# A change to a kernel

A Trainium2 kernel in Tile. Each change is traced through the code before it is run; then its result is given, and at the end why.

## The inputs

From the reference program:

~~~python
D_MODEL = 2048
BATCH = 1
SEQ = 256
DEPTH = 2
A_HEADS = 8
A_HEAD_DIM = 128
A_ROT_DIM = A_HEAD_DIM // 4
IDX_HEADS = 16
IDX_DIM = 64
IDX_ROT_DIM = IDX_DIM // 4
TOPK_MAX = 256
MLA_HEADS = 8
MLA_NOPE = 128
MLA_ROPE = 64
MLA_V = 128
Q_LORA = 512
KV_LORA = 256
FFN_DIM = -(-8 * D_MODEL // (3 * 256)) * 256
ROPE_THETA = 500000.0
MLA_ROPE_THETA = 10000.0
ALPHA = (2 * DEPTH) ** 0.25
BETA = (8 * DEPTH) ** -0.25
LN_EPS = 1e-5
RMS_EPS = 1e-6
Q_BLOCK = 128
SPARSE_Q_BLOCK = 64
A_WIDTH = A_HEADS * A_HEAD_DIM
IN_SIZES = (A_WIDTH, A_WIDTH, A_WIDTH, IDX_HEADS * IDX_DIM, IDX_HEADS, IDX_DIM, Q_LORA, KV_LORA, MLA_ROPE)
IN_COLS = sum(IN_SIZES)
kernel_name = "hybrid_dsa_mla_deepnorm_block"
_drawn_inputs = setup_inputs
def setup_inputs(seed: int = 0) -> dict:
    key = jax.random.key(seed)
    ks = jax.random.split(key, 16)
    f32 = jnp.float32
    nrm = lambda k, shape, scale: jax.random.normal(k, shape, f32) * scale
    mix_width = A_WIDTH + MLA_HEADS * MLA_V
    return {
        "x": jax.random.normal(ks[0], (BATCH, SEQ, D_MODEL), f32),
        "positions": jnp.broadcast_to(jnp.arange(SEQ, dtype=jnp.int32), (BATCH, SEQ)),
        "w_in": nrm(ks[1], (DEPTH, D_MODEL, IN_COLS), D_MODEL ** -0.5),
        "g_cq": 1.0 + nrm(ks[2], (DEPTH, Q_LORA), 0.02),
        "g_ckv": 1.0 + nrm(ks[3], (DEPTH, KV_LORA), 0.02),
        "w_uq": nrm(ks[4], (DEPTH, Q_LORA, MLA_HEADS * (MLA_NOPE + MLA_ROPE)), Q_LORA ** -0.5),
        "w_ukv": nrm(ks[5], (DEPTH, KV_LORA, MLA_HEADS * (MLA_NOPE + MLA_V)), KV_LORA ** -0.5),
        "w_o": nrm(ks[6], (DEPTH, mix_width, D_MODEL), BETA * mix_width ** -0.5),
        "ln1_g": 1.0 + nrm(ks[7], (DEPTH, D_MODEL), 0.02),
        "ln1_b": nrm(ks[8], (DEPTH, D_MODEL), 0.02),
        "w_gate": nrm(ks[9], (DEPTH, D_MODEL, FFN_DIM), D_MODEL ** -0.5),
        "w_up": nrm(ks[10], (DEPTH, D_MODEL, FFN_DIM), D_MODEL ** -0.5),
        "w_down": nrm(ks[11], (DEPTH, FFN_DIM, D_MODEL), BETA * FFN_DIM ** -0.5),
        "ln2_g": 1.0 + nrm(ks[12], (DEPTH, D_MODEL), 0.02),
        "ln2_b": nrm(ks[13], (DEPTH, D_MODEL), 0.02),
    }
def setup_inputs(seed=0):
    import zlib
    import numpy as np
    out = dict(_drawn_inputs(seed))
    spreads = {}
    factors = {'g_cq': 8.0, 'g_ckv': 8.0}
    for name, (base, spread) in spreads.items():
        noise = np.random.default_rng([zlib.crc32(name.encode()), seed]).standard_normal(out[name].shape)
        drawn = base * np.exp(spread * noise) if base else spread * noise
        out[name] = __import__('jax').numpy.asarray(drawn.astype(out[name].dtype))
    for name, factor in factors.items():
        out[name] = (out[name] * factor).astype(out[name].dtype)
    return out
~~~

## The kernel

This version passes the check below. Parts that the changes do not touch are left out, as marked.

~~~python
import math
from contextlib import ExitStack
import numpy as np
import concourse.bass as bass
import concourse.tile as tile
from concourse import mybir
from concourse._compat import with_exitstack
from concourse.masks import make_identity
F32 = mybir.dt.float32
F32R = mybir.dt.float32r
I32 = mybir.dt.int32
AF = mybir.ActivationFunctionType
ALU = mybir.AluOpType
AX = mybir.AxisListType
PSUM = bass.MemoryType.PSUM
P = 128
D = 2048
S = 256
NT = S // P
DEPTH = 2
A_HEADS, A_DIM, A_ROT = 8, 128, 32
I_HEADS, I_DIM, I_ROT = 16, 64, 16
M_HEADS, M_NOPE, M_ROPE, M_V = 8, 128, 64, 128
QL, KVL = 512, 256
FFN = 5632
TOPK = min(256, S // 4)
THETA, M_THETA = 500000.0, 10000.0
ALPHA = (2 * DEPTH) ** 0.25
LN_EPS, RMS_EPS = 1e-5, 1e-6
A_SCALE = A_DIM ** -0.5
M_SCALE = (M_NOPE + M_ROPE) ** -0.5
IW_SCALE = I_HEADS ** -0.5 * I_DIM ** -0.5
BIG = 1e38
MASKED = -3.0e38
TAKEN = -3.4e38
KU = 2
C = 512
NKT = D // P
NFC = FFN // C
RAW = 4
UNITS, MORE = 5, 2
RAWMORE, RAWSUM = 6, 2
HALF = NKT // KU // 2
SOONER = 60
SOON = 200
FIRSTD = 2
T2, T2MORE = 4, 6
ORDER = {1: "NSQS", 5: "SSSS", 7: "SSSS", 9: "SSSS"}
UNIT = {"NSQS": (0, 2, 3, 1), "SSQS": (1, 2, 0, 3), "SSSS": (1, 2, 0, 3)}
ALLFROM = 2
def quads(fc):
    order = ORDER.get(fc, "SSQS")
    return list(zip(order, UNIT[order]))
QI0, TA, QI1, TB, KA0, QA0, VA0, KA1, QA1, VA1 = range(10)
IN_BLOCKS = [(3072, 512), (4096, 512), (3584, 512), (4608, 400), (1024, 512), (0, 512),
             (2048, 512), (1536, 512), (512, 512), (2560, 512)]
def _freqs():
    def f(theta, rot):
        half = rot // 2
        e = np.float32(-2.0) * np.arange(half, dtype=np.float32) / np.float32(rot)
        return [float(v) for v in np.float32(theta) ** e]
    return f(THETA, A_ROT) + f(M_THETA, M_ROPE)
@with_exitstack
def hybrid_trunk(ctx: ExitStack, tc: tile.TileContext, x, xt_in, pos, w_in, g_cq, g_ckv, w_uq,
                 w_ukv, w_o, ln1_g, ln1_b, ln1_T, w_gu, w_down, ln2_g, ln2_b, ln2_T, out):
    nc = tc.nc
    const = ctx.enter_context(tc.tile_pool(name="const", bufs=1))
    sb = ctx.enter_context(tc.tile_pool(name="sb", bufs=1))
    ps = ctx.enter_context(tc.tile_pool(name="ps", bufs=1, space=PSUM))
    hbm = ctx.enter_context(tc.tile_pool(name="hbm", bufs=1, space=bass.MemoryType.DRAM))
    uid = [0]
    def nm(s):
        uid[0] += 1
        return f"{s}{uid[0]}"
    def t8(shape, dt, s):
        return sb.tile(shape, dt, name=nm(s), tag="a8", bufs=10)
    phase = {"name": None, "pool": None, "cm": None, "n": 0}
    def turn(name):
        if phase["cm"] is not None:
            phase["cm"].__exit__(None, None, None)
        phase["cm"] = None
        if name is not None:
            phase["cm"] = tc.tile_pool(name=nm(name), bufs=1)
            phase["pool"] = phase["cm"].__enter__()
        phase["name"] = name
    def pt(shape, dt, s, tag=None, bufs=1):
        assert phase["name"] == "att"
        return phase["pool"].tile(shape, dt, name=nm(s), tag=tag or s, bufs=bufs)
    def t4(shape, dt, s):
        return pt(shape, dt, s, "a4", 8)
    def t2(shape, s, dt=F32):
        if phase["name"] == "att":
            phase["t2"] = phase.get("t2", 0) + 1
            if phase["t2"] * T2MORE % (T2 + T2MORE) < T2MORE:
                return pt(shape, dt, s, "t2", T2MORE)
        return sb.tile(shape, dt, name=nm(s), tag="t2", bufs=T2)
    def small(shape, s, bufs=4):
        return sb.tile(shape, F32, name=nm(s), tag=s, bufs=bufs)
    turns = {}
    def bank(i, s):
        return ps.tile([P, C], F32, name=nm(s), tag=f"b{i}", bufs=1)
    def in_turn(s, first, n):
        turns[s] = turns.get(s, -1) + 1
        return bank(first + turns[s] % n, s)
    def acc():
        return in_turn("acc", 0, 4)
    def trp():
        return in_turn("tr", 4, 2)
    def att():
        return ps.tile([P, 2, C], F32, name=nm("att"), tag="b67", bufs=1)
    mm = nc.tensor.matmul
    def f(ap):
        return ap.bitcast(F32)
    xt = [t8([P, D], F32, "x") for _ in range(NT)]
    def halves():
        return [t8([P, 2, NKT // 2, P], F32R, "xhl") for _ in range(2)]
    xT = [halves() for _ in range(NT)]
    def x_parts(x, k, n):
        ks = slice(k % (NKT // 2), k % (NKT // 2) + n)
        return tuple(x[k // (NKT // 2)][:, i, ks, :] for i in range(2))
    def load_xT(u):
        s = t2([P, NT, KU, P], "xs")
        nc.sync.dma_start(s, xt_in[u])
        for t in range(NT):
            split(*x_parts(xT[t], KU * u, KU), s[:, t])
    def load_x():
        for t in range(NT):
            nc.sync.dma_start(xt[t], x[t * P:(t + 1) * P, :])
    ident = const.tile([P, P], F32, name="ident")
    masks = {}
    mhalf = const.tile([P, 1], F32, name="mhalf")
    make_identity(nc, ident)
    def warm_up(n):
        tps = [acc() for _ in range(4)]
        for i in range(n):
            nc.tensor.transpose(tps[i % 4][:, :P], ident, ident)
    def make_masks():
        cmask, selmask = (pt([P, S], F32, s) for s in ("cmask", "selmask"))
        masks.update(c=cmask, sel=selmask)
        nc.gpsimd.memset(cmask, 0.0)
        nc.gpsimd.affine_select(out=cmask[:, P:], in_=cmask[:, P:], compare_op=ALU.is_ge, fill=MASKED,
                                base=0, pattern=[[-1, P]], channel_multiplier=1)
        nc.vector.tensor_scalar(selmask, cmask, 1.0 / 3.0, -BIG, ALU.mult, ALU.add)
    def causal(m, t):
        return m if t else m[:, P:]
    freqs = _freqs()
    NF = len(freqs)
    cosA = const.tile([P, NT, 16], F32, name="cosA")
    cosM = const.tile([P, NT, 32], F32, name="cosM")
    sinA = const.tile([P, NT, 2, 16], F32, name="sinA")
    sinM = const.tile([P, NT, 2, 32], F32, name="sinM")
    def rope_tables():
        work = t2([P, 9, NF], "rope")
        invf = work[:, 8, :]
        for i, v in enumerate(freqs):
            nc.gpsimd.memset(invf[:, i:i + 1], v)
        pos_i = const.tile([P, NT], I32, name="pos_i")
        with nc.allow_non_contiguous_dma(reason="one position per partition"):
            nc.gpsimd.dma_start(pos_i, pos.rearrange("o (t p) -> p (o t)", p=P))
        pos_f = const.tile([P, NT], F32, name="pos_f")
        nc.vector.tensor_copy(pos_f, pos_i)
        a, ab = work[:, 0:2, :], work[:, 6:8, :]
        for t in range(NT):
            nc.vector.tensor_scalar(a[:, t, :], invf, pos_f[:, t:t + 1], None, ALU.mult)
        af = a.rearrange("p t f -> p (t f)")
        k, kh = (work[:, i:i + 2, :].rearrange("p t f -> p (t f)") for i in (2, 4))
        magic = 1.5 * 2.0 ** 23
        two_pi = 2.0 * math.pi
        parts, rest = [], two_pi
        for bits in (8, 8, 8):
            e = math.floor(math.log2(rest)) + 1 - bits
            c = math.floor(rest / 2.0 ** e) * 2.0 ** e
            parts.append(c)
            rest -= c
        parts.append(float(np.float32(rest)))
        def rounded(dst, src, scale):
            nc.vector.tensor_scalar(dst, src, scale, magic, ALU.mult, ALU.add)
            nc.vector.tensor_scalar(dst, dst, magic, None, ALU.subtract)
        def take(m):
            for c in parts:
                nc.vector.scalar_tensor_tensor(af, m, -c, af, op0=ALU.mult, op1=ALU.add)
        rounded(k, af, 1.0 / two_pi)
        rounded(kh, k, 2.0 ** -11)
        nc.vector.tensor_scalar(kh, kh, 2.0 ** 11, None, ALU.mult)
        nc.vector.tensor_tensor(k, k, kh, op=ALU.subtract)
        for c in parts:
            for m in (kh, k):
                nc.vector.scalar_tensor_tensor(af, m, -c, af, op0=ALU.mult, op1=ALU.add)
# ... lines 189 to 192 left out
        hp = const.tile([P, 1], F32, name="hp")
        nc.vector.memset(hp, math.pi / 2)
        nc.vector.scalar_tensor_tensor(ab.rearrange("p t f -> p (t f)"), af, -1.0, af, op0=ALU.mult, op1=ALU.max)
        for c, s, lo, hi in ((cosA, sinA, 0, 16), (cosM, sinM, 16, 48)):
            nc.scalar.activation(c, ab[:, :, lo:hi], AF.Sin, bias=hp, scale=-1.0)
            nc.scalar.activation(s[:, :, 1, :], a[:, :, lo:hi], AF.Sin)
            nc.vector.tensor_scalar(s[:, :, 0, :], s[:, :, 1, :], -1.0, None, ALU.mult)
    def rope(dst, src, nh, hd, rot, cos, sin):
        half = rot // 2
        s3 = src.rearrange("p (h d) -> p h d", d=hd)
        d3 = dst.rearrange("p (h d) -> p h d", d=hd)
        a = t2([P, nh, 2, half], "ra")
        b = t2([P, nh, 2, half], "rb")
        for j in range(2):
            nc.vector.tensor_tensor(a[:, :, j, :], s3[:, :, j * half:(j + 1) * half],
                                    cos.unsqueeze(1).to_broadcast([P, nh, half]), op=ALU.mult)
            nc.vector.tensor_tensor(b[:, :, j, :], s3[:, :, (1 - j) * half:(2 - j) * half],
                                    sin[:, j, :].unsqueeze(1).to_broadcast([P, nh, half]), op=ALU.mult)
        nc.vector.tensor_tensor(d3[:, :, 0:rot], a.rearrange("p h j k -> p h (j k)"),
                                b.rearrange("p h j k -> p h (j k)"), op=ALU.add)
    tasks, units_gone = [], [0]
    def step(task):
        try:
            task[0] = units_gone[0] + (next(task[1]) or 1)
        except StopIteration:
            tasks.remove(task)
    def tick():
        units_gone[0] += 1
        for task in list(tasks):
            if task in tasks and task[0] <= units_gone[0]:
                step(task)
    def spawn(gen):
        task = [0, gen]
        tasks.append(task)
        step(task)
        return task
    def behind(*before):
        while any(b in tasks for b in before):
            yield 1
    def finish(*ends):
        while any(e in tasks for e in ends):
            for task in list(tasks):
                if any(e in tasks for e in ends):
                    step(task)
    def some(key, have, more):
        if phase["name"] == "more":
            phase[key] = phase.get(key, 0) + 1
            if phase[key] * more % (have + more) < more:
                return phase["pool"], more
        return sb, have
    def load_raw(src, n):
        pool, bufs = some("raw", RAW, RAWMORE)
        raw = pool.tile([P, KU * C], F32, name=nm("raw"), tag="raw", bufs=bufs)
        nc.sync.dma_start(raw[:, :n], src)
        return raw
    def load_sum(a, b):
        raw = phase["pool"].tile([P, KU * C], F32, name=nm("sum"), tag="sum", bufs=RAWSUM)
        nc.gpsimd.dma_start(raw, a)
        nc.gpsimd.dma_start(raw, b, accum_op=ALU.add)
        return raw
    latest = {}
    def not_until_now(*tiles):
        for v in tiles:
            nc.gpsimd.tensor_tensor(v[:, 0:1], mhalf, f(latest["wh"][:, 0:1]), op=ALU.add)
    def parts(raw, n, own=None):
        if own is not None:
            wh, wl = own[:, 0], own[:, 1]
        else:
            pool, bufs = some("n", UNITS, MORE)
            wh = pool.tile([P, KU * C], F32R, name=nm("wh"), tag="wh", bufs=bufs)
            wl = pool.tile([P, KU * C], F32R, name=nm("wl"), tag="wl", bufs=bufs)
        latest["wh"] = wh
        nc.scalar.activation(wh[:, :n], raw[:, :n], AF.Copy)
        nc.vector.tensor_tensor(wl[:, :n], raw[:, :n], f(wh[:, :n]), op=ALU.subtract)
        return wh[:, :n].rearrange("p (k c) -> p k c", k=KU), wl[:, :n].rearrange("p (k c) -> p k c", k=KU)
    def load_unit(src, n):
        return parts(load_raw(src, n), n)
    def proj(units, lhs, n, before=None, split_t=None, banks=None):
        o = [bank(i, "acc") for i in banks] if banks else [acc() for _ in range(NT)]
        loaded = []
        last = len(units) - 1
        def go(t, u):
            (wh, wl), ks = loaded[u], units[u][1]
            for j, k in enumerate(ks):
                h, l = lhs(t, k)
                a, b = wh[:, j, :n], wl[:, j, :n]
                first, final = u == 0 and j == 0, u == last and j == len(ks) - 1
                mm(o[t][:, :n], h, a, start=first, stop=False)
                mm(o[t][:, :n], h, b, start=False, stop=False)
                mm(o[t][:, :n], l, a, start=False, stop=final)
        for u, (src, ks) in enumerate(units):
            if before is not None:
                before(u)
            loaded.append(load_unit(src, src.shape[-1]))
            for t in range(1 if split_t else NT):
                go(t, u)
            tick()
        if split_t:
            split_t()
            for u in range(len(units)):
                go(1, u)
                tick()
        return o
    def transpose4(srcs, psum):
        for i, s in enumerate(srcs):
            nc.tensor.transpose(psum[:, i * P:(i + 1) * P], s, ident)
    def split(hi, lo, src):
        nc.scalar.activation(hi, src, AF.Copy)
        nc.vector.tensor_tensor(lo, src, f(hi), op=ALU.subtract)
    def xlhs(xT):
        return lambda t, k: tuple(m[:, 0, :] for m in x_parts(xT[t], k, 1))
    def moments(y, eps):
        st = small([P, D // C, 6], "bnst")
        for c in range(D // C):
            nc.vector.bn_stats(st[:, c, :], y[:, c * C:(c + 1) * C])
        mv = small([P, 2], "bnmv")
        nc.vector.bn_aggr(mv, st.rearrange("p c s -> p (c s)"))
        rs = small([P, 1], "bnrs")
        ve = small([P, 1], "bnve")
        nc.vector.tensor_scalar(ve, mv[:, 1:2], eps, None, ALU.add)
        nc.gpsimd.tensor_tensor(rs, ve, mhalf, op=ALU.pow)
        return mv[:, 0:1], rs
    def minus_mean(m):
        mu, rs = m
        nb = small([P, 1], "bnnb")
        nc.vector.scalar_tensor_tensor(nb, mu, -1.0, rs, op0=ALU.mult, op1=ALU.mult)
        return nb
    def norm_T(gbT, y, xT, wait, eps):
# ... lines 321 to 327 left out
        for c in range(D // C):
            tp = trp() if c < 2 else pair[:, c - 2, :]
            transpose4([y[:, c * C + i * P:c * C + (i + 1) * P] for i in range(4)], tp)
            v = t2([P, 4, P], "v")
# ... lines 332 to 336 left out
            nc.vector.tensor_copy(hi, v)
            nc.vector.tensor_tensor(lo, v, f(hi), op=ALU.subtract)
            yield 1
    def load_gbT(src):
        gbT = sb.tile([P, 2, NKT], F32, name=nm("gbT"), tag="gbT", bufs=2)
        nc.gpsimd.dma_start(gbT, src)
        return gbT
    def affine(g, b, c):
        sl = slice(c * C, (c + 1) * C)
        gc = t2([P, C], "g")
        nc.gpsimd.dma_start(gc, g[sl].partition_broadcast(P))
        for t in range(NT):
            nc.vector.tensor_tensor(xt[t][:, sl], xt[t][:, sl], gc, op=ALU.mult)
            nc.gpsimd.dma_start(xt[t][:, sl], b[sl].partition_broadcast(P), accum_op=ALU.add)
    def gains():
        g, b, b2 = (t8([P, D], F32, s) for s in ("gall", "ball", "ball"))
        for d, v in ((g, ln2_g), (b, ln2_b), (b2, ln2_b)):
            nc.gpsimd.dma_start(d, v[DEPTH - 1].partition_broadcast(P))
        return g, b, b2
    def norm_out(t, gb, m):
        mu, rs = m
        g, b, b2 = gb
        nb = minus_mean(m)
        def store(v, c0, n, queue=nc.sync):
            queue.dma_start(out[t * P:(t + 1) * P, c0:c0 + n], v)
        late = []
        for c in range(D // C):
            sl = slice(c * C, (c + 1) * C)
            y = xt[t][:, sl]
            if t and c == 0:
                nc.vector.scalar_tensor_tensor(y, y, mu, g[:, sl], op0=ALU.subtract, op1=ALU.mult)
                nc.vector.scalar_tensor_tensor(y, y, rs, b[:, sl], op0=ALU.mult, op1=ALU.add)
                store(y, c * C, C)
                continue
            nc.scalar.activation(y, y, AF.Identity, bias=nb, scale=rs)
            nc.vector.tensor_tensor(y, y, g[:, sl], op=ALU.mult)
            if not t and c < 2:
                nc.gpsimd.dma_start(b2[:, sl], y, accum_op=ALU.add)
                late.append(c)
                continue
            halves = 2 if t and c == D // C - 1 else 1
            n = C // halves
            for h in range(halves):
# ... lines 380 to 385 left out
    def softmax_head(lg, t, n):
        mx = small([P, 1], "mx")
        nc.vector.tensor_reduce(mx, lg, axis=AX.X, op=ALU.max, negate=True)
        sm = small([P, 1], "sm")
        nc.scalar.activation(lg, lg, AF.Exp, bias=mx, accum_out=sm)
        rc = small([P, 1], "rc")
        nc.vector.reciprocal(rc, sm)
        nc.vector.tensor_scalar(lg, lg, rc, None, ALU.mult)
# ... lines 394 to 421 left out
    def layer(l, xT, norms, last):
        xk = xlhs(xT)
        def in_chunk(b, before=None, split_t=None):
            n = IN_BLOCKS[b][1]
            return proj([(w_in[b][l, u], range(u * KU, (u + 1) * KU)) for u in range(NKT // KU)], xk, n,
                        before, split_t)
        def transpose_out(s, dst):
            tp = trp()
            transpose4([s[:, j * P:(j + 1) * P] for j in range(4)], tp)
            nc.scalar.activation(dst, tp.rearrange("p (k t) -> p k t", k=4), AF.Copy)
        cosI = [cosA[:, t, 0::2] for t in range(NT)]
        sinI = [sinA[:, t, :, 0::2] for t in range(NT)]
        def heads_T(o, nh, hd, rot, cos, sin, dst):
            ss = []
            for t in range(NT):
                s = t2([P, C], "hd")
                if rot < hd:
                    nc.scalar.activation(s, o[t], AF.Copy)
                rope(s, o[t], nh, hd, rot, cos[t], sin[t])
                ss.append(s)
            yield 3
            for t in range(NT):
                transpose_out(ss[t], dst[:, :, t * P:(t + 1) * P])
        def dup_rope(src, cos, sin, rot):
            s = t2([P, 2, 64], "dup")
            nc.scalar.activation(s[:, 0, :], src, AF.Copy)
            rope(s[:, 0, :], src, 1, 64, rot, cos, sin)
            nc.vector.tensor_copy(s[:, 1, :], s[:, 0, :])
            return s
        def dup_T(s, tp):
            transpose4([s.rearrange("p a b -> p (a b)")], tp)
        def dup_out(dst, t, tp):
            nc.scalar.activation(dst[:, t * P:(t + 1) * P], tp[:, :P], AF.Copy)
        def ta_post(o):
            ss = []
            for t in range(NT):
                nc.vector.tensor_scalar(wi[t], o[t][:, 0:I_HEADS], IW_SCALE, None, ALU.mult)
                ss.append(dup_rope(o[t][:, 16:80], cosI[t], sinI[t], I_ROT))
                nc.scalar.activation(cq[t][:, 0:432], o[t][:, 80:512], AF.Copy)
            yield 2
            for t in range(NT):
                tp = trp()
                dup_T(ss[t], tp)
                dup_out(kiT, t, tp)
        def rms(src, n, g):
            y = t2([P, n], "rn")
            ss = small([P, 1], "ss")
            nc.scalar.activation(y, src, AF.Square, accum_out=ss)
            ve = small([P, 1], "rve")
            nc.gpsimd.tensor_scalar(ve, ss, 1.0 / n, RMS_EPS, ALU.mult, ALU.add)
            rs = small([P, 1], "rrs")
            nc.gpsimd.tensor_tensor(rs, ve, mhalf, op=ALU.pow)
            nc.vector.scalar_tensor_tensor(y, src, rs, g, op0=ALU.mult, op1=ALU.mult)
            return y
        def rms_T(y, n, tp):
            transpose4([y[:, i * P:(i + 1) * P] for i in range(n // P)], tp)
        def rms_out(n, dst, t, tp):
            tv = tp[:, :n].rearrange("p (k t) -> p k t", t=P)
            with tc.high_priority(offset=SOON):
                split(dst[:, 0, :, t * P:(t + 1) * P], dst[:, 1, :, t * P:(t + 1) * P], tv)
# ... lines 482 to 538 left out
        def cqk(t, k):
            return cqT[:, 0, k, t * P:(t + 1) * P], cqT[:, 1, k, t * P:(t + 1) * P]
        def ckk(t, k):
            return ckvT[:, 0, k, t * P:(t + 1) * P], ckvT[:, 1, k, t * P:(t + 1) * P]
# ... lines 543 to 558 left out
        def mla_half(hf):
            qn = t4([P, 4, S], F32, "qn")
            kn = t4([P, 4, S], F32, "kn")
            vb = t4([P, NT, C], F32, "vb")
            nope_T(qn, [w_uq[hf][l, u] for u in range(2)], QL // P, cqT)
            nope_T(kn, [w_ukv[hf][l, 0]], KVL // P, ckvT)
            o = proj([(w_ukv[2 + hf][l, 0], range(2))], ckk, C)
            for t in range(NT):
                nc.scalar.activation(vb[:, t, :], o[t], AF.Copy)
            return qn, kn, vb
# ... lines 569 to 574 left out
            def logits(h0, dst):
                ts = [slice(t * P, (t + 1) * P) for t in range(NT)]
                for j in range(2):
                    for t in range(NT):
                        h = (h0 + j) % 4
                        mm(dst[j][t], qn[:, h, ts[t]], kn[:, h, :P * (t + 1)], start=t == 0, stop=False)
                for t in range(NT):
                    for j in range(2):
                        pr = slice(64 * j, 64 * j + 64)
                        mm(dst[j][t], qpT[pr, h0 // 2, ts[t]], kpT[pr, :P * (t + 1)], start=False, stop=t == NT - 1)
# ... lines 585 to 588 left out
        def dsa_qk(b):
            dst = t4([P, 4, S], F32, "qk")
            o = in_chunk(b)
            return dst, spawn(heads_T(o, 4, A_DIM, A_ROT, [cosA[:, t] for t in range(NT)],
                                      [sinA[:, t] for t in range(NT)], dst))
        def dsa_v(b):
            va = t4([P, NT, C], F32, "va")
            o = in_chunk(b)
            for t in range(NT):
                nc.scalar.activation(va[:, t, :], o[t], AF.Copy)
            return va
# ... lines 600 to 604 left out
            def logits(h0, dst):
                for j in range(2):
                    for t in range(NT):
                        h = (h0 + j) % 4
                        mm(dst[j][t], qaT[:, h, t * P:(t + 1) * P], kaT[:, h, :P * (t + 1)], start=t == 0,
                           stop=t == NT - 1)
# ... lines 611 to 614 left out
        ready = {}
        def presums():
            for fc, u in [(fc, u) for fc in range(1, NFC) for k, u in quads(fc) if k == "Q"]:
                def load(i, v):
                    d = pt([P, KU * C], F32, "q", bufs=4)
                    not_until_now(d)
                    nc.gpsimd.dma_start(d, w_gu[i][l, fc, v])
                    return d
# ... lines 623 to 627 left out
                yield 4
                gate = pt([P, 1], F32, "gate", bufs=2)
                nc.gpsimd.tensor_tensor(gate, b12[:, 0:1], f(latest["wh"][:, 0:1]), op=ALU.add)
                nc.vector.tensor_tensor(b12, b12, b22, op=ALU.add)
                nc.vector.tensor_tensor(b11, b12, b11, op=ALU.add)
                yield 1
                nc.vector.tensor_tensor(b22, b11, b22, op=ALU.subtract)
                nc.vector.tensor_tensor(b21, b11, b21, op=ALU.add)
                yield 1
                ready[fc] = {}
                for i, (name, v) in enumerate((("p7", b12), ("p6", b11), ("p5", b22), ("p4", b21))):
                    d = hbm.tile([P, KU * C], F32, name=nm("q"), tag=f"{l}_{fc}_{name}", bufs=1)
                    nc.gpsimd.dma_start(d, v)
                    ready[fc][name] = d
                    if i % 2:
                        yield 1
        def aff(c):
            if l:
                affine(ln2_g[l - 1], ln2_b[l - 1], c)
        qi_whole = t8([P, I_HEADS // 2, S], F32, "qiT")
        qiT = [qi_whole[:, 0:4, :], qi_whole[:, 4:8, :]]
        if l == 0:
# ... lines 650 to 654 left out
            rope_tables()
        else:
            o = in_chunk(QI0, None, lambda: finish(*norms))
            turn("att")
            make_masks()
        p_qi0 = spawn(heads_T(o, 8, I_DIM, I_ROT, cosI, sinI, qiT[0]))
        aff(0)
        kiT, kpT = pt([P, S], F32, "kiT"), pt([P, S], F32, "kpT")
        wi = [pt([P, I_HEADS], F32, "wi", bufs=2) for _ in range(NT)]
        cq = [pt([P, QL], F32, "cq", bufs=2) for _ in range(NT)]
        cqT = t8([P, 2, QL // P, S], F32R, "cqT")
        ckvT = t4([P, 2, KVL // P, S], F32R, "ckvT")
# ... lines 667 to 699 left out
        def olhs(t, k):
            g, h = ("A", k) if k < A_HEADS else ("B", k - A_HEADS)
            return tuple(m[:, h, t * P:(t + 1) * P] for m in oT[g])
        first = [8, 10, 12, 14, 0, 2]
        for c in range(D // C):
            o = proj([(w_o[l, c, k // KU], range(k, k + KU)) for k in first], olhs, C)
            for t in range(NT):
                sl = xt[t][:, c * C:(c + 1) * C]
                nc.vector.scalar_tensor_tensor(sl, sl, ALPHA, o[t], op0=ALU.mult, op1=ALU.add)
        finish(*a)
        def many(shape):
            return phase["pool"].tile(shape, F32R, name=nm("many"), tag="many", bufs=1)
        def last_pass(unit, ks, lhs, then, by):
            us = []
            two = many([P, 2, 2, KU * C])
            for c in range(D // C):
                own = two[:, c] if c < 2 else t8([P, 2, KU * C], F32R, "own")
                us.append([load_unit(unit(c, ks[0]), KU * C), parts(load_raw(unit(c, ks[1]), KU * C), KU * C, own)])
            for t in range(NT):
                for c in range(D // C):
                    o = acc()
                    for i, k0 in enumerate(ks):
                        wh, wl = us[c][i]
                        for j in range(KU):
                            h, lo = lhs(t, k0 + j)
                            mm(o, h, wh[:, j, :], start=i == 0 and j == 0, stop=False)
                            mm(o, h, wl[:, j, :], start=False, stop=False)
                            mm(o, lo, wh[:, j, :], start=False, stop=i == len(ks) - 1 and j == KU - 1)
                        tick()
                    sl = xt[t][:, c * C:(c + 1) * C]
                    with tc.high_priority(offset=SOON):
                        nc.vector.scalar_tensor_tensor(sl, o, by, sl, op0=ALU.mult, op1=ALU.add)
                then(t)
        finish(early)
        turn("more")
        gbT = load_gbT(ln1_T[l])
        xT, norms = [], []
        def then(t, eps=LN_EPS):
            xT.append(halves())
            norms.append(spawn(norm_T(gbT, xt[t], xT[t], 5 if t else 6, eps)))
        last_pass(lambda c, k: w_o[l, c, k // KU], [4, 6], olhs, then, 1.0)
        xk = xlhs(xT)
        def gu(i, fc, split_t=None):
            return proj([(w_gu[i][l, fc, u], range(u * KU, (u + 1) * KU)) for u in range(NKT // KU)], xk, C,
                        None, split_t)
        sums = {}
        def few():
            return t8([P, 4, 2, 2, P], F32R, "few")
        def sum_operands(*groups):
            for k0, n, place in groups:
                def x(t, i):
                    v = t2([P, n, P], "av")
                    hi, lo = x_parts(xT[t], k0 + i * NKT // 2, n)
                    nc.vector.tensor_tensor(v, f(hi), f(lo), op=ALU.add)
                    return v
                def diff(i, y, z):
                    v = t2([P, n, P], "sv")
                    nc.vector.tensor_tensor(v, y, z, op=ALU.subtract)
                    hi, lo = where[:, i, 0], where[:, i, 1]
                    split(hi, lo, v)
                    for k in range(n):
                        sums[f"s{i + 1}", k0 + k] = hi[:, k, :], lo[:, k, :]
                    return v
                a21 = x(1, 0)
                where = place()
                s1 = diff(0, a21, x(1, 1))
                a11 = x(0, 0)
                s2 = diff(1, a11, s1)
                diff(2, a21, a11)
                diff(3, x(0, 1), s2)
        def slhs(name):
            return lambda k: sums[name, k]
        def hidden(gs, us, hT, wait, b0):
            s = phase["pool"].tile([P, NT, C], F32, name=nm("silu"), tag="silu", bufs=1) if isinstance(gs, list) else gs
            for t in range(NT):
                nc.scalar.activation(s[:, t, :], gs[t] if isinstance(gs, list) else gs[:, t, :], AF.Silu)
            if isinstance(us, list):
                for t in range(NT):
                    nc.vector.tensor_tensor(s[:, t, :], s[:, t, :], us[t], op=ALU.mult)
            else:
                nc.vector.tensor_tensor(s, s, us, op=ALU.mult)
            yield wait
            for t in range(NT):
# ... lines 783 to 786 left out
        BANKS = {"c11": 4, "c21": 5, "p1": 0, "p5": 1, "p6": 2, "p7": 3}
        INTO = {"p2": "c11", "p4": "c21", "p3": "c12"}
        def gate_up(fc, order, between):
            o, begun = {}, set()
            def passes(name, lhs, ks, w, final):
                if name not in o:
                    if name in BANKS:
                        o[name] = bank(BANKS[name], "gu_" + name)
                    else:
                        pair = o["up"] = att()
                        o["c12"], o["c22"] = pair[:, 0, :], pair[:, 1, :]
                for j, k in enumerate(ks):
                    h, l = lhs(k)
                    a, b = w[0][:, j, :], w[1][:, j, :]
                    end = final and j == len(ks) - 1
                    mm(o[name], h, a, start=name not in begun, stop=False)
                    begun.add(name)
                    mm(o[name], h, b, start=False, stop=False)
                    mm(o[name], l, a, start=False, stop=end)
            def token(t):
                return lambda k: xk(t, k)
            def unit(u):
                return range(u * KU, (u + 1) * KU)
            def plain_quad(u, first, lastz):
                for i, col in enumerate(("c11 c21", "c12 c22")):
                    vs = (u, u + HALF)
                    ws = [load_unit(w_gu[i][l, fc, v], KU * C) for v in vs] if first else [None, None]
                    for a in range(2):
                        for b in range(2):
                            t, j = (a, b) if first else (b, a)
                            if ws[j] is None:
                                ws[j] = load_unit(w_gu[i][l, fc, vs[j]], KU * C)
                            name = col.split()[t]
                            passes(name, token(t), unit(vs[j]), ws[j], lastz and i == 1 and a == b == 1)
                        tick()
            def wino_quad(u, final, made):
                ADD, SUB = ALU.add, ALU.subtract
                if not made:
                    r12 = load_sum(w_gu[1][l, fc, u], w_gu[1][l, fc, u + HALF])
                r11, r21, r22 = (load_raw(w_gu[i][l, fc, v], KU * C) for i, v in ((0, u), (0, u + HALF), (1, u + HALF)))
                def p(i, lhs, raw, ks):
                    w = parts(raw, KU * C)
                    name = INTO.get(i, i)
                    passes(name, lhs, ks, w, final)
                def on(d, x, y, op):
                    with tc.high_priority(offset=SOONER):
                        nc.vector.tensor_tensor(d, x, y, op=op)
                if final:
                    e = phase["pool"].tile([P, NT, C], F32, name=nm("e"), tag="e", bufs=1)
                    g = phase["pool"].tile([P, NT, C], F32, name=nm("g"), tag="silu", bufs=1)
                lo_, hi_ = unit(u), unit(u + HALF)
                p("p1", token(0), r11, lo_)
                if final:
                    with tc.high_priority(offset=SOONER):
                        nc.scalar.activation(e[:, 0, :], o["p1"], AF.Copy)
                p("p2", token(0), r21, hi_)
                if final:
                    on(g[:, 0, :], e[:, 0, :], o["c11"], ADD)
                tick()
                p("p3", slhs("s4"), r22, lo_)
                if made:
                    r6, r7, r4, r5 = (load_raw(ready[fc][i], KU * C) for i in ("p6", "p7", "p4", "p5"))
                else:
                    nc.vector.tensor_tensor(r11, r12, r11, op=ADD)
                    r6, r7, r4, r5 = r11, r12, r21, r22
                p("p6", slhs("s2"), r6, lo_)
                if final:
                    on(e[:, 0, :], o["p6"], e[:, 0, :], SUB)
                tick()
                if not made:
                    nc.vector.tensor_tensor(r21, r11, r21, op=ADD)
                p("p7", slhs("s3"), r7, lo_)
                if final:
                    on(e[:, 1, :], e[:, 0, :], o["p7"], ADD)
                if not made:
                    nc.vector.tensor_tensor(r22, r11, r22, op=SUB)
                p("p4", token(1), r4, hi_)
                if final:
                    on(g[:, 1, :], o["c21"], e[:, 1, :], SUB)
                    if lastp is None:
                        on(e[:, 0, :], e[:, 0, :], o["c12"], ADD)
                    else:
                        on(e, e, o["up"], ADD)
                tick()
                p("p5", slhs("s1"), r5, lo_)
                if final:
                    on(e, e, o["p5"].unsqueeze(1).to_broadcast([P, NT, C]), ADD)
                tick()
                if final:
                    return g, e
            lastp = max((i for i, q in enumerate(order) if q[0] == "plain"), default=None)
            for i, (kind, u) in enumerate(order):
                if kind == "plain":
                    plain_quad(u, i == 0, i == lastp)
                else:
                    r = wino_quad(u, i == len(order) - 1, kind == "made")
                if i == 0 and between:
                    between()
            return r
        def down(pair, cols, banks, between=None):
            per = C // P // KU
            o = {}
            for w, (fc, hT, task) in enumerate(pair):
                finish(task)
                for i, c in enumerate(cols):
                    if w == 0:
                        o[c] = [bank(b, "acc") for b in banks[i]]
                    for u in range(per):
                        wh, wl = load_unit(w_down[l, c, per * fc + u], KU * C)
                        for t in range(NT):
                            for j in range(KU):
                                h, lo = (hT[:, i, u * KU + j, t * P:(t + 1) * P] for i in range(2))
                                begin, end = (w, u, j) == (0, 0, 0), (w, u, j) == (1, per - 1, KU - 1)
                                mm(o[c][t], h, wh[:, j, :], start=begin, stop=False)
                                mm(o[c][t], h, wl[:, j, :], start=False, stop=False)
                                mm(o[c][t], lo, wh[:, j, :], start=False, stop=end)
                        tick()
                    if w == 0 and i == 0 and between:
                        between()
                    for t in range(NT) if w else ():
                        d = t2([P, C], "d")
                        nc.scalar.activation(d, o[c][t], AF.Copy, scale=1.0 / ALPHA)
                        nc.gpsimd.dma_start(xt[t][:, c * C:(c + 1) * C], d, accum_op=ALU.add)
        def down_lhs(hTs):
            def lhs(t, k):
                h, j = hTs[k // 4], k % 4
                return h[:, 0, j, t * P:(t + 1) * P], h[:, 1, j, t * P:(t + 1) * P]
            return lhs
        def behind_ffn(t):
            eps = LN_EPS / ALPHA ** 2
            if last:
                with tc.high_priority(offset=SOON):
                    ms.append(moments(xt[t], eps))
            else:
                then(t, eps)
        held = []
        def spawn_hidden(fc, g, u):
            hT = t8([P, 2, 4, S], F32R, "hT")
            held.append((fc, hT, spawn(hidden(g, u, hT, 3, 2 if fc + 1 < FIRSTD else 4))))
        def first_operands():
            sum_operands((0, 2, few))
        def down_half(fc):
            down(held[:2], (2, 3) if fc % 2 else (0, 1), ((2, 3), (0, 1)), first_operands if fc == ALLFROM else None)
            if fc % 2:
                del held[:2]
        def finish_hidden():
            finish(*[h[2] for h in held])
# ... lines 934 to 938 left out
        spawn_hidden(0, g, u)
        for fc in range(1, NFC):
            if fc >= FIRSTD:
                down_half(fc)
                finish_hidden()
            g, u = gate_up(fc, [({"N": "plain", "S": "wino", "Q": "made"}[k], v) for k, v in quads(fc)],
                           finish_hidden if fc < FIRSTD else None)
            if fc < FIRSTD:
                for c in range(2, D // C):
                    affine(ln1_g[l], ln1_b[l], c)
            spawn_hidden(fc, g, u)
        xT, norms, ms = [], [], []
        if last:
            gb = gains()
        else:
            gbT = load_gbT(ln2_T[l])
        down_half(NFC)
        finish_hidden()
        turns["acc"] = 1
        u0 = C // P // KU * (NFC - 1)
        last_pass(lambda c, k: w_down[l, c, u0 + k // KU], [0, KU], down_lhs([held[0][1]]), behind_ffn, 1.0 / ALPHA)
        if last:
            for t in range(NT):
                norm_out(t, gb, ms[t])
        return xT, norms
    norms = []
    for l in range(DEPTH):
        xT, norms = layer(l, xT, norms, l == DEPTH - 1)
    turn(None)
def _blocks(w, cols):
    L, K, _ = w.shape
    w = w[:, :, cols].reshape(L, K // (KU * P), KU, P, -1)
    return np.ascontiguousarray(w.transpose(0, 1, 3, 2, 4)).reshape(L, K // (KU * P), P, -1)
def kernel(**inputs):
# ... lines 973 to 977 left out
    def given(name, v):
        v = np.ascontiguousarray(v)
        arrays[f"in_{name}_dram"] = v
        return nc.dram_tensor(f"in_{name}_dram", v.shape, mybir.dt.from_np(v.dtype), kind="ExternalInput").ap()
    def columns(w, n):
        return np.stack([_blocks(w, slice(c, c + n)) for c in range(0, w.shape[2], n)], axis=1)
    x = a["x"].reshape(S, D)
    args = [given("x", x), given("xt", x.reshape(NT, P, NKT // KU, KU, P).transpose(2, 4, 0, 3, 1)), given("pos", a["positions"])]
# ... lines 986 to 1001 left out
    args.append(nc.dram_tensor("out_0_dram", (S, D), F32, kind="ExternalOutput").ap())
# ... lines 1003 to 1007 left out
~~~

## The check

Each version is built for the chip and then run in the instruction-level simulator with its race detector on. The run must end, and the outputs must be finite and agree with the reference within bounds. A version can fail by a data race, a semaphore race, a deadlock, NaN or inf, wrong values, a read of memory that it has not written, or a refusal by the build. The simulator fills memory that was never written with NaN and refuses most reads of bytes that still belong to an earlier tile. Tile gives a tile its slot at its first write; tiles of one tag take their slots in the order in which the code first writes them, while other ready work may be reordered; a deadlock over slots is found when the kernel is built. The race detector takes semaphore waits and drains, with what follows from them, as order. Queue order serves between TensorE's matmuls and transposes, except in the row-tile case below; on another engine it does not order a compute instruction's write after an earlier compute instruction's read, whatever the distance. It also counts as data races, when nothing orders them, two engines on one PSUM bank and 32-partition quadrant, reads included; two matmuls from different row tiles of one tiling mode into one bank and quadrant; and two Pool instructions in which different Q7 cores both read or both write the same 16 partitions, the cores being counted from each operand's start partition. A wait on an engine's compute instruction covers its earlier compute instructions. Most reads of SBUF or PSUM bytes last written under another tensor's name are refused, padding included.

## Change 1, to the kernel above

~~~diff
--- before.py
+++ after.py
@@ -37,15 +37,15 @@
 C = 512
 NKT = D // P
 NFC = FFN // C
-RAW = 4
-UNITS, MORE = 5, 2
-RAWMORE, RAWSUM = 6, 2
+RAW = 2
+UNITS, MORE = 2, 1
+RAWMORE = 4
 HALF = NKT // KU // 2
 SOONER = 60
 SOON = 200
 FIRSTD = 2
 T2, T2MORE = 4, 6
-ORDER = {1: "NSQS", 5: "SSSS", 7: "SSSS", 9: "SSSS"}
+ORDER = {1: "NSQS", 3: "SSSS", 6: "SSSS", 9: "SSSS"}
 UNIT = {"NSQS": (0, 2, 3, 1), "SSQS": (1, 2, 0, 3), "SSSS": (1, 2, 0, 3)}
 ALLFROM = 2
 def quads(fc):
@@ -234,37 +234,81 @@
             for task in list(tasks):
                 if any(e in tasks for e in ends):
                     step(task)
-    def some(key, have, more):
-        if phase["name"] == "more":
-            phase[key] = phase.get(key, 0) + 1
-            if phase[key] * more % (have + more) < more:
-                return phase["pool"], more
-        return sb, have
+    def raw_pair(pool, i):
+        return pool.tile([P, 2, KU * C], F32, name=nm("raw"), tag=f"raw{i}", bufs=1)
+    def w_pair(pool, i, n=2):
+        return [pool.tile([P, n, KU * C], F32R, name=nm(s), tag=f"{s}{i}", bufs=1) for s in ("wh", "wl")]
+    kept = {"raw": [raw_pair(sb, i) for i in range(RAW)], "w": [w_pair(sb, i) for i in range(UNITS)]}
+    single = w_pair(sb, "s", 1)
+    place = {"raw": None, "w": None}
+    count = {"raw": 0, "w": 0, "one": 0}
+    def pair_of(key, make, have, more):
+        n = count[key]
+        count[key] += 1
+        place[key] = None
+        if phase["name"] != "more":
+            return kept[key][n % have]
+        mine = phase.setdefault(key, {})
+        i = n % (have + more)
+        if i < have:
+            return kept[key][i]
+        if i not in mine:
+            mine[i] = make(phase["pool"], i)
+        return mine[i]
+    def raw_two():
+        return pair_of("raw", raw_pair, RAW, RAWMORE)
+    def raw_one():
+        r = place["raw"]
+        if r is None:
+            r = raw_two()
+            place["raw"] = r
+            return r[:, 0]
+        place["raw"] = None
+        return r[:, 1]
+    def w_two():
+        return pair_of("w", w_pair, UNITS, MORE)
+    def w_one():
+        r = place["w"]
+        if r is None:
+            count["one"] += 1
+            if count["one"] % (UNITS + 1 + (MORE if phase["name"] == "more" else 0)) == 0:
+                return [m[:, 0] for m in single]
+            r = w_two()
+            place["w"] = r
+            return [m[:, 0] for m in r]
+        place["w"] = None
+        return [m[:, 1] for m in r]
     def load_raw(src, n):
-        pool, bufs = some("raw", RAW, RAWMORE)
-        raw = pool.tile([P, KU * C], F32, name=nm("raw"), tag="raw", bufs=bufs)
+        raw = raw_one()
         nc.sync.dma_start(raw[:, :n], src)
         return raw
-    def load_sum(a, b):
-        raw = phase["pool"].tile([P, KU * C], F32, name=nm("sum"), tag="sum", bufs=RAWSUM)
+    def load_raws(*srcs):
+        raw = raw_two()
+        for i, src in enumerate(srcs):
+            if src is not None:
+                nc.sync.dma_start(raw[:, i], src)
+        return raw
+    def load_sum(raw, a, b):
         nc.gpsimd.dma_start(raw, a)
         nc.gpsimd.dma_start(raw, b, accum_op=ALU.add)
-        return raw
     latest = {}
     def not_until_now(*tiles):
         for v in tiles:
             nc.gpsimd.tensor_tensor(v[:, 0:1], mhalf, f(latest["wh"][:, 0:1]), op=ALU.add)
     def parts(raw, n, own=None):
         if own is not None:
-            wh, wl = own[:, 0], own[:, 1]
+            wh, wl = own
         else:
-            pool, bufs = some("n", UNITS, MORE)
-            wh = pool.tile([P, KU * C], F32R, name=nm("wh"), tag="wh", bufs=bufs)
-            wl = pool.tile([P, KU * C], F32R, name=nm("wl"), tag="wl", bufs=bufs)
+            wh, wl = w_one()
         latest["wh"] = wh
         nc.scalar.activation(wh[:, :n], raw[:, :n], AF.Copy)
         nc.vector.tensor_tensor(wl[:, :n], raw[:, :n], f(wh[:, :n]), op=ALU.subtract)
         return wh[:, :n].rearrange("p (k c) -> p k c", k=KU), wl[:, :n].rearrange("p (k c) -> p k c", k=KU)
+    def parts_two(raw):
+        wh, wl = w_two()
+        nc.scalar.activation(wh, raw, AF.Copy)
+        nc.vector.tensor_tensor(wl, raw, f(wh), op=ALU.subtract)
+        return [tuple(m[:, i].rearrange("p (k c) -> p k c", k=KU) for m in (wh, wl)) for i in range(2)]
     def load_unit(src, n):
         return parts(load_raw(src, n), n)
     def proj(units, lhs, n, before=None, split_t=None, banks=None):
@@ -280,16 +324,24 @@
                 mm(o[t][:, :n], h, a, start=first, stop=False)
                 mm(o[t][:, :n], h, b, start=False, stop=False)
                 mm(o[t][:, :n], l, a, start=False, stop=final)
-        for u, (src, ks) in enumerate(units):
+        def load(u):
             if before is not None:
                 before(u)
-            loaded.append(load_unit(src, src.shape[-1]))
+            loaded.append(load_unit(units[u][0], units[u][0].shape[-1]))
+        ahead = last if split_t else last + 1
+        for u in range(ahead):
+            load(u)
             for t in range(1 if split_t else NT):
                 go(t, u)
             tick()
         if split_t:
             split_t()
-            for u in range(len(units)):
+            go(1, 0)
+            tick()
+            load(last)
+            go(0, last)
+            tick()
+            for u in range(1, len(units)):
                 go(1, u)
                 tick()
         return o
@@ -714,7 +766,7 @@
             two = many([P, 2, 2, KU * C])
             for c in range(D // C):
                 own = two[:, c] if c < 2 else t8([P, 2, KU * C], F32R, "own")
-                us.append([load_unit(unit(c, ks[0]), KU * C), parts(load_raw(unit(c, ks[1]), KU * C), KU * C, own)])
+                us.append([load_unit(unit(c, ks[0]), KU * C), parts(load_raw(unit(c, ks[1]), KU * C), KU * C, [own[:, i] for i in range(2)])])
             for t in range(NT):
                 for c in range(D // C):
                     o = acc()
@@ -810,24 +862,26 @@
             def plain_quad(u, first, lastz):
                 for i, col in enumerate(("c11 c21", "c12 c22")):
                     vs = (u, u + HALF)
-                    ws = [load_unit(w_gu[i][l, fc, v], KU * C) for v in vs] if first else [None, None]
+                    ws = parts_two(load_raws(*(w_gu[i][l, fc, v] for v in vs)))
                     for a in range(2):
                         for b in range(2):
                             t, j = (a, b) if first else (b, a)
-                            if ws[j] is None:
-                                ws[j] = load_unit(w_gu[i][l, fc, vs[j]], KU * C)
                             name = col.split()[t]
                             passes(name, token(t), unit(vs[j]), ws[j], lastz and i == 1 and a == b == 1)
                         tick()
             def wino_quad(u, final, made):
                 ADD, SUB = ALU.add, ALU.subtract
+                if made:
+                    q = ready[fc]
+                    r2 = load_raws(w_gu[1][l, fc, u + HALF], q["p7"])
+                else:
+                    r2 = raw_two()
+                    load_sum(r2[:, 1], w_gu[1][l, fc, u], w_gu[1][l, fc, u + HALF])
+                r1 = load_raws(w_gu[0][l, fc, u], w_gu[0][l, fc, u + HALF])
                 if not made:
-                    r12 = load_sum(w_gu[1][l, fc, u], w_gu[1][l, fc, u + HALF])
-                r11, r21, r22 = (load_raw(w_gu[i][l, fc, v], KU * C) for i, v in ((0, u), (0, u + HALF), (1, u + HALF)))
-                def p(i, lhs, raw, ks):
-                    w = parts(raw, KU * C)
-                    name = INTO.get(i, i)
-                    passes(name, lhs, ks, w, final)
+                    nc.sync.dma_start(r2[:, 0], w_gu[1][l, fc, u + HALF])
+                def p(i, lhs, w, ks):
+                    passes(INTO.get(i, i), lhs, ks, w, final)
                 def on(d, x, y, op):
                     with tc.high_priority(offset=SOONER):
                         nc.vector.tensor_tensor(d, x, y, op=op)
@@ -835,32 +889,35 @@
                     e = phase["pool"].tile([P, NT, C], F32, name=nm("e"), tag="e", bufs=1)
                     g = phase["pool"].tile([P, NT, C], F32, name=nm("g"), tag="silu", bufs=1)
                 lo_, hi_ = unit(u), unit(u + HALF)
-                p("p1", token(0), r11, lo_)
+                w = parts_two(r1)
+                p("p1", token(0), w[0], lo_)
                 if final:
                     with tc.high_priority(offset=SOONER):
                         nc.scalar.activation(e[:, 0, :], o["p1"], AF.Copy)
-                p("p2", token(0), r21, hi_)
+                p("p2", token(0), w[1], hi_)
                 if final:
                     on(g[:, 0, :], e[:, 0, :], o["c11"], ADD)
                 tick()
-                p("p3", slhs("s4"), r22, lo_)
+                w = parts_two(r2)
+                p("p3", slhs("s4"), w[0], lo_)
                 if made:
-                    r6, r7, r4, r5 = (load_raw(ready[fc][i], KU * C) for i in ("p6", "p7", "p4", "p5"))
+                    r1 = load_raws(q["p6"], q["p4"])
                 else:
-                    nc.vector.tensor_tensor(r11, r12, r11, op=ADD)
-                    r6, r7, r4, r5 = r11, r12, r21, r22
-                p("p6", slhs("s2"), r6, lo_)
+                    nc.vector.tensor_tensor(r1[:, 0], r2[:, 1], r1[:, 0], op=ADD)
+                    nc.vector.tensor_tensor(r1[:, 1], r1[:, 0], r1[:, 1], op=ADD)
+                p("p7", slhs("s3"), w[1], lo_)
+                tick()
+                w = parts_two(r1)
+                p("p6", slhs("s2"), w[0], lo_)
                 if final:
                     on(e[:, 0, :], o["p6"], e[:, 0, :], SUB)
-                tick()
-                if not made:
-                    nc.vector.tensor_tensor(r21, r11, r21, op=ADD)
-                p("p7", slhs("s3"), r7, lo_)
-                if final:
                     on(e[:, 1, :], e[:, 0, :], o["p7"], ADD)
-                if not made:
-                    nc.vector.tensor_tensor(r22, r11, r22, op=SUB)
-                p("p4", token(1), r4, hi_)
+                if made:
+                    r5 = load_raw(q["p5"], KU * C)
+                else:
+                    r5 = r2[:, 0]
+                    nc.vector.tensor_tensor(r5, r1[:, 0], r5, op=SUB)
+                p("p4", token(1), w[1], hi_)
                 if final:
                     on(g[:, 1, :], o["c21"], e[:, 1, :], SUB)
                     if lastp is None:
@@ -868,7 +925,7 @@
                     else:
                         on(e, e, o["up"], ADD)
                 tick()
-                p("p5", slhs("s1"), r5, lo_)
+                p("p5", slhs("s1"), parts(r5, KU * C, [m[:, 0] for m in single]), lo_)
                 if final:
                     on(e, e, o["p5"].unsqueeze(1).to_broadcast([P, NT, C]), ADD)
                 tick()
@@ -891,8 +948,8 @@
                 for i, c in enumerate(cols):
                     if w == 0:
                         o[c] = [bank(b, "acc") for b in banks[i]]
-                    for u in range(per):
-                        wh, wl = load_unit(w_down[l, c, per * fc + u], KU * C)
+                    ws = parts_two(load_raws(*(w_down[l, c, per * fc + u] for u in range(per))))
+                    for u, (wh, wl) in enumerate(ws):
                         for t in range(NT):
                             for j in range(KU):
                                 h, lo = (hT[:, i, u * KU + j, t * P:(t + 1) * P] for i in range(2))
~~~

### Trace

1. The hunks, in the diff's order.
 - Constants: `RAW` 4→2, `UNITS, MORE` 5,2→2,1, `RAWMORE` 6→4, and `RAWSUM` goes. `ORDER` moves its "SSSS" entries to 3, 6, 9.
 - `some` goes. `kept`, `single`, `place`, `count`, `pair_of` and the `raw_*`/`w_*` helpers come in, with tags `raw{i}`, `wh{i}`, `wl{i}`, `whs`, `wls`, each bufs=1.
 - `load_raw`, `load_raws`, `load_sum`, `parts` and `parts_two` use these long-lived pairs.
 - `proj`: the split path loads the last unit after `go(1, 0)`.
 - `last_pass`: `own` becomes a list.
 - `plain_quad`, `wino_quad`: pairs, and p7 before p6. p5 uses `single`.
 - `down`: `parts_two` over its two units.

2. Space per partition. A raw pair is 2·1024·4 = 8 KiB. In `sb`, raw is 2·8 = 16 KiB against 4·4 = 16 before. The w pairs take 2·16 + 8 = 40 KiB against 5·8 = 40. In the "more" pool, raw takes 4·8 = 32 against 24+8 = 32, and w takes 16 against 16. There is no growth.

3. `ORDER`. Three of fc 1..10 carry no Q both before and after (5, 7, 9; now 3, 6, 9). `presums` and `gate_up` both read `quads(fc)`, so `ready[fc]` exists for the same fc that ask for "made". In "SSSS" `lastp` is None and the branch reads only `o["c12"]`, as it is written to do. This closes, as far as the printed part of `presums` goes.

4. Arithmetic of `wino_quad`, not made. r2[:,1] = b12+b22 and r2[:,0] = b22; r1 = (b11, b21). `parts_two(r2)` reads both before any change. Then r1[:,0] = r12+b11, r1[:,1] = that + b21, r5 = r1[:,0] − b22. The old code gave p7 = r12, p6 = r12+b11, p4 = p6+b21, p5 = p6−b22. These are the same. In the made case r2 = (b22, p7), r1 = (p6, p4), r5 = p5. `on(e[:, 1, :], e[:, 0, :], o["p7"], ADD)` follows the p6 subtraction as before. Values agree.

5. PSUM in that function. p7 goes to bank 3 and p6 to bank 2. Each starts through `name not in begun`, and the two banks are separate, so swapping their order clears no other group's bits. The SBUF vector ops have SBUF operands from partition 0, and `load_sum` stays on GpSimd, where the Trainium skill puts accumulating DMAs.

6. Does the split path keep unit 0 alive? In "more", w slots cycle A0 A1 B0 B1 C0 C1 s. `count["one"] % (2 + 1 + 1)` picks `single` once in four non-pending calls, so the period is 7. Units 0..6 take seven slots; `go(1, 0)` is traced before `load(last)` reuses unit 0's slot. Units 1..7 then stay intact. The tracked read-before-write covers the reuse.

7. `last_pass` holds four `w_one` results: at most one pending half, two pairs and `single`. Could the change of modulus from `n % 2` to `n % 3` at `turn("more")` repeat a pair whose half is held? That depends on the number of units in the attention part, some of whose lines are left out, so it stays possible and undecided.

8. Lifetimes of the extra pairs. In "more", `mine = phase.setdefault(key, {})` and `mine[i] = make(phase["pool"], i)`. For raw i = n % 6, so i = 2..5 come from the phase pool; for w i = n % 3, so i = 2 does. Who empties `mine`? `turn` is printed whole. It exits `phase["cm"]`, opens a new pool, and sets `"cm"`, `"pool"`, `"name"`. It never touches `phase["raw"]` or `phase["w"]`. The old code stored only a counter under its key and called `.tile` on the current pool each time, so surviving a turn was harmless there. Now tiles survive.

9. Run the turns. Layer 0's `turn("more")` opens pool M0. Its first raw calls (8 in `last_pass`, giving 4 pairs, then 8 per `gu`) fill `mine[2..5]` with M0 tiles, and w's `mine[2]` as well. Layer 1 begins with `in_chunk(QI0, ...)`, still in M0, which is legitimate. Then `turn("att")` closes M0 and opens A1. Layer 1's `turn("more")` closes A1 and opens M1. The first `raw_two` with n % 6 ≥ 2 finds `i not in mine` false and returns an M0 tile. `last_pass` takes four consecutive pairs, so at least two of them have i in 2..5. The use is certain.

10. What does that do to M0's memory? A tile's release depends on all its accessors, and these now include layer 1's `nc.sync.dma_start(raw[:, :n], src)` and `nc.scalar.activation(wh[:, :n], raw[:, :n], AF.Copy)` in phase M1. A1 takes over the space M0 gave back: its a4, t2, q and mask tiles wait for M0's tiles to be released. The M1 accessors of the M0 tiles write weights for `last_pass`. That comes after layer 1's attention in the code, and M1's pool itself follows A1's.

11. Could the late accessors run early, so that the M0 tiles are released anyway? The weight DMAs alone need no attention data, but their conversions feed matmuls in `last_pass`, whose `olhs` reads `oT`, which comes from A1's tiles. The same w and raw tiles are reused unit after unit, so w's `mine[2]` cannot have its last use before those matmuls have read earlier contents. Those matmuls need A1's results, and A1 needs the space. That is a circle: A1 tile → release of the M0 tile → matmul of layer 1 → A1 result.

12. Alternatives to step 11. If a pool's exit freed the bytes at once, the stale tiles would lie over A1 and M1 tiles such as "many" and "silu", giving reads of bytes written under another name. A builder check on a closed pool is also conceivable. The stated rule that a release depends on every accessor favours the circle, found when the kernel is built.

13. `place` also outlives a turn: a pending w half from M0 may be handed out once in A1. This has the same root and adds one more late accessor. `latest["wh"]` may likewise name an M0 tile for a GpSimd read in attention.

14. Weighing. The arithmetic, banks and space of the rewrite hold. The certain fault is `mine` outliving its pool, met in layer 1 on every schedule. The modulus change in step 7 is only possible. The forecast is a slot deadlock at build, with a read of another tile's bytes as the next likeliest form.

Verdict before the run: it deadlocks (chance of passing: 6 in 100).

### Result

The version deadlocked.

~~~text
DeadlockException: Deadlock detected!
Tile acc815_8448 (needed by I-8453, InstMatmult from kernel.py::324) is waiting for a slot of tag 'b2' of pool 'ps' (bufs=1); all of that tag's slots are held by acc772_8052.
Tile acc816_8449 (needed by I-8459, InstMatmult from kernel.py::324) is waiting for a slot of tag 'b3' of pool 'ps' (bufs=1); all of that tag's slots are held by acc773_8053.
If the tiles on a line above must be live at the same time, raise bufs= for their tag or give some of them another tag.
  line 1060, in kernel: with tile.TileContext(nc) as tc:
~~~

## Trying a fix

Steps 8 to 11 found it; step 13's pending halves share its root. Likely `acc772_8052` and `acc773_8053` are layer 1's QI0 banks, whose `heads_T` reads wait for attention space; `acc815_8448` and `acc816_8449`, QI1's at I-8453 and I-8459, then lack `b2` and `b3`.

~~~diff
--- before.py
+++ after.py
@@ -84,4 +84,7 @@
             phase["pool"] = phase["cm"].__enter__()
         phase["name"] = name
+        for key in place:
+            place[key] = None
+            phase.pop(key, None)
     def pt(shape, dt, s, tag=None, bufs=1):
         assert phase["name"] == "att"
~~~

Each turn now forgets the closed pool's pairs and pending halves, so layer 1 makes its own and attention waits only for earlier work. Space stays as counted. With no half carried over, the four `w_one` results of `last_pass` are distinct, which also settles step 7. The split `proj` still has seven distinct slots. The remaining risk is a fault hidden behind the deadlock, in later code or in left-out callers that hold units longer than five slots allow. Chance of passing: 83 in 100.

The patched version passed the check.

The run confirms that emptying the caches at each `turn` ends the deadlock and leaves the results right; the patched version was not run on a chip. It cures the fault and gives up at most a pending half of a kept raw pair and one of a kept w pair at a turn. Resetting `place` was not tested alone. That the banks belong to QI0 and QI1 stays a reading resting partly on left-out lines. `latest["wh"]` is still not cleared.

## Why change 1 failed

A tile is released only after all its accessors. That rule is Tile's own, and the stale reuse that meets it is in the code. Before the change these lines were protected because `some` kept only a counter under its key, and each load called `.tile` on `sb` or on the pool then open. No load could reach back into a closed pool. That attention wants the old pool's space is inferred; the message shows only the PSUM end.

On a chip. The build stops while the instructions are being ordered, so no program exists and nothing reaches a chip.

The trace in hindsight. The forecast before the run was right. Steps 8 and 9 decided it, and steps 10 and 11 give the circle.

The patched version resets `place` at each turn, so no pending half crosses one, and the first pairs taken in a "more" phase are distinct; step 7's doubt is closed there. Whether the failing version ever carried a half over a turn is not shown. The patch does not clear `latest["wh"]`; whether it is ever read stale rests on left-out lines, and the check passed with it as it is. Step 12's alternatives, bytes freed at once or a check on a closed pool, did not come first. Step 3 rested partly on the left-out lines of `presums`, and step 7 on those of attention.

To carry over. When a change replaces a per-use `.tile` call by tiles cached in a dictionary, check that none of them is used after the pool behind it has closed, for instance because the cache is emptied there, and follow the first reuse after the close.
